# A change to a kernel

A Trainium2 kernel in raw Bass. Each change is traced through the code before it is run; then its result is given, and at the end why.

## The inputs

From the reference program:

~~~python
D_MODEL = 1024
BATCH = 1
SEQ = 256
DEPTH = 2
FOURIER_WIDTH = D_MODEL // 2
FOURIER_GROUPS = 4
CONV_WIDTH = D_MODEL // 2
CONV_KERNEL = 31
HEAD_DIM = 64
N_Q_HEADS = D_MODEL // HEAD_DIM
N_KV_HEADS = N_Q_HEADS // 4
WINDOW = 128
BLOCK = 128
ROPE_THETA = 10000.0
N_EXPERTS = 16
EXPERT_FF = D_MODEL
CAPACITY_FACTOR = 2
EPS = 1e-6
N_EVEN = (DEPTH + 1) // 2
N_ODD = DEPTH // 2
F32 = jnp.float32
D_FF = 2816
Q_BLOCK = 128
N_BRANCH = 3
SB_HEADS = 8
SB_HD = 64
MLA_HEADS = 8
MLA_NOPE = 64
MLA_ROPE = 32
MLA_V = 64
MLA_Q_LORA = 256
MLA_KV_LORA = 128
NSA_HEADS = 8
NSA_GROUPS = 2
NSA_REP = NSA_HEADS // NSA_GROUPS
NSA_HD = 64
CMP_LEN = 32
CMP_STRIDE = 16
CMP_HIDDEN = 128
SLC_LEN = 64
SLC_TOPK = 16
SLC_Q_CHUNK = 64
WIN = 512
FORCE_SCORE = 1e3
NEG_INF = -1e30
SB_W = SB_HEADS * SB_HD
NSA_KV_W = NSA_GROUPS * NSA_HD
N_IN = sum(IN_SIZES)
_drawn_inputs = setup_inputs
def setup_inputs(seed=0):
    out = dict(first_inputs(seed))
    for name, value in second_inputs(seed + 1).items():
        if name != "x":
            out[name + "_2"] = value
    return out
def setup_inputs(seed=0):
    import zlib
    import numpy as np
    out = dict(_drawn_inputs(seed))
    spreads = {}
    factors = {'mix_norm_g': 7.908,
     'ffn_norm_g': 4.654,
     'conv_b': 5.565,
     'conv_ln_g': 8.0,
     'conv_ln_b': 8.0,
     'attn_sink': 8.0,
     'router_b': 8.0,
     'mla_q_norm_2': 8.0,
     'mla_kv_norm_2': 5.108,
     'mla_qk_gain_q_2': 8.0,
     'mla_qk_gain_k_2': 8.0,
     'nsa_q_gain_2': 8.0,
     'nsa_k_gain_2': 8.0}
    for name, (base, spread) in spreads.items():
        noise = np.random.default_rng([zlib.crc32(name.encode()), seed]).standard_normal(out[name].shape)
        drawn = base * np.exp(spread * noise) if base else spread * noise
        out[name] = __import__('jax').numpy.asarray(drawn.astype(out[name].dtype))
    for name, factor in factors.items():
        out[name] = (out[name] * factor).astype(out[name].dtype)
    return out
~~~

## The kernel

This version passes the check below. Parts that the changes do not touch are left out, as marked.

~~~python
import itertools
import math
import numpy as np
import concourse.bass as bass
from concourse import mybir
from concourse.alu_op_type import AluOpType as ALU
F32 = mybir.dt.float32
I32 = mybir.dt.int32
F32R = mybir.dt.float32r
ACT = mybir.ActivationFunctionType
AX = mybir.AxisListType
P = 128
S = 256
TT = S // P
D = 1024
KT = D // P
EPS = 1e-6
NEG = -1e30
N_EXP, CAP = 16, 32
GRP = P // CAP
QUAD = 4
N_GRP = N_EXP // GRP
# ... lines 23 to 26 left out
CONV_N = S + CONV_K // 2 + 1
SPARE = CONV_N // 2 + 1 - P
HD = 64
# ... lines 30 to 33 left out
N_SLOT = 14
LENT = 6
# ... lines 36 to 43 left out
class Event:
    def __init__(self, nc, name, keys):
        self.name, self.sem, self.n = name, nc.alloc_semaphore("s_" + name), 0
        self.place = {key if type(key) is tuple else (key,): i + 1 for i, key in enumerate(keys)}
    def at(self, *key):
        key = key[0] if len(key) == 1 and type(key[0]) is tuple else key
        return self.sem, self.place[key]
    def inc(self, *key):
        key = key[0] if len(key) == 1 and type(key[0]) is tuple else key
        self.n += 1
        assert self.place[key] == self.n, (self.name, key, self.place[key], self.n)
        return self.sem, 1
class Line:
    def __init__(self, nc, name):
        self.sem, self.n, self.now = nc.alloc_semaphore("s_own_" + name), 0, None
    def own(self):
        self.n += 1
        self.now = (self.sem, self.n)
        return self.sem, 1
    def ev(self, event, *key):
        step = event.inc(*key)
        self.now = event.at(*key)
        return step
def keys(*dims):
    return list(itertools.product(*[range(d) if type(d) is int else d for d in dims]))
# ... lines 69 to 148 left out
    out, at = {}, 0
# ... lines 150 to 183 left out
def pack_spectrum():
    w = 2 * np.pi / CONV_N
    f, g, n, tap = np.arange(P), P + np.arange(SPARE), np.arange(S), np.arange(CONV_K) - CONV_K // 2
    scale = np.where(np.arange(P + SPARE) % (CONV_N // 2) == 0, 1.0, 2.0) / CONV_N
# ... lines 188 to 196 left out
    back = scale[P:, None] * np.concatenate([cos(g, n), -sin(g, n)], 1)
    back = np.concatenate([back[:, 0:S], back[:, S:], np.zeros((32 - 2 * SPARE, S))], 0)
# ... lines 199 to 202 left out
def build(nc, A, consts, n_col, n_row):
    T, V, C, G, Y = nc.tensor, nc.vector, nc.scalar, nc.gpsimd, nc.sync
# ... lines 205 to 210 left out
    xn = sb("xn", TT, D)
    hT_at = -(-nc.sbuf_base // 32) * 32
    hT = sb("hT", KT, S)
# ... lines 214 to 219 left out
    stat = sb("stat", 64)
    off, at = {}, 0
    for name, a in consts.items():
        if name == EARLY_CONSTS[0]:
            shared_at = at
# ... lines 225 to 229 left out
    const_sb = sb("const_sb", max(early_end, late_end))
# ... lines 231 to 243 left out
    busy_r = nc.alloc_sbuf_tensor_at("busy_r", [P, 512], F32R, offset=gates_at)
# ... lines 245 to 262 left out
        def __init__(self, plain, rounded, size, at=0):
# ... lines 264 to 344 left out
    ff.hT = r.take(KT, 2 * S, rounded=True)
# ... lines 346 to 348 left out
    for call in range(1, 4):
# ... lines 350 to 388 left out
    mx.E, mx.pT = a.take(8, 32), a.take(8, P)
    a, r = arena_from(mark_o), lent_from(3 * TT * D)
    mx.y, mx.prod = a.take(TT, D), a.take(2, 512)
# ... lines 392 to 394 left out
    r = lent_from(3 * TT * D)
# ... lines 396 to 398 left out
    E.inputs, E.cols_in = nc.alloc_semaphore("s_inputs"), nc.alloc_semaphore("s_cols_in")
    E.late_in, E.bias_in = nc.alloc_semaphore("s_late_in"), nc.alloc_semaphore("s_bias_in")
    E.router_in = [nc.alloc_semaphore(f"s_router_in{n}") for n in range(2)]
    E.ident_in, E.x_in = nc.alloc_semaphore("s_ident_in"), nc.alloc_semaphore("s_x_in")
    E.cond_a = Event(nc, "cond_silu", keys(1))
    E.cond_v = Event(nc, "cond", ["zero", 0])
    E.mod_slice = Event(nc, "mod_products", keys(4, 12))
    E.mod_part = Event(nc, "mod_parts", keys(4))
    E.gate_part = Event(nc, "gate_parts", (0, 1, 3))
    E.ahead_part = Event(nc, "ahead_gate_part", keys(1))
    E.mod_cols = Event(nc, "mod_columns", [(m, c) for m in range(4) for c in range(2 if m == 2 else 1)])
    E.mod_biased = Event(nc, "mod_biased", [(m, c) for m in range(4) for c in range(2 if m == 2 else 1)])
    E.mod_gate = Event(nc, "mod_gate", [(m, n) for m in (0, 1, 3) for n in range(2)])
# ... lines 412 to 421 stand in the diff
    E.hT_dve = Event(nc, "hT_dve", [(u, k) for u in range(11) if u != 4 for k in range(KT) if u not in routed or k % 2 == 0])
    E.gained = Event(nc, "gained", keys(4))
    E.hT_whole = Event(nc, "hT_whole", [(u, k) for u in (6, 9) for k in (0, 4, 5, 6, 1, 2, 3, 7)])
    E.hT_sum = Event(nc, "hT_sum", [(u, k) for u in split_shift for k in range(0, KT, 2)])
# ... lines 426 to 428 left out
    E.cut_high, E.cut_low = Event(nc, "cut_high", pieces), Event(nc, "cut_low", pieces)
    final = {(st, c, n - 1) for st, c, n in stages if st != "mi"} | {("mo", c, p) for c in range(2) for p in (1, 3, 5)}
    products = {"fc": 6, "at": 6, "ff": FT, "mi": 9, "mo": 0}
    E.cut_used = Event(nc, "cut_multiplied", [(st, c, p) for st, c, n in stages for p in range(products[st], n)
                                              if (st, c, p) not in final])
    E.rows = Event(nc, "rows_product", [(st, c, p, b) for st, c, n in stages for p in range(n) if (st, c, p) in final
                                        for b in range(4)])
    E.fc_pe = Event(nc, "fc_pe", ["gate0", "gate1", "value0", "value1", "taps", ("f", 0), ("f", 1), "ahead", ("f", 2), ("f", 3), *[("back", j) for j in range(4)],
                                    "mean"] + [("ch", g) for g in range(4)] + ["var"] + [("seq", g) for g in range(4)])
    E.fc_act = Event(nc, "fc_act", [("sig", n) for n in range(TT)] + ["w", "wx"] + [("uf", n) for n in range(4)] +
                     [("conv", n) for n in range(4)] + [("mid", g) for g in range(4)] + [("std", 0)] + [("yf", g) for g in range(4)] +
                     [(s, n) for n in range(4) for s in ("silu", "yc")])
    E.fc_dve = Event(nc, "fc_dve", [("glu", n) for n in range(TT)] + ["gw"] +
                     [("cen", 0), ("sq", 0), ("var", 0)] + [("norm", n) for n in range(4)] + [("yf", g) for g in range(4)] +
                     [("yc", n) for n in range(4)])
    E.spectrum_in = nc.alloc_semaphore("s_spectrum_in")
    E.zeroed = Event(nc, "pool_zeroed", ["TB"])
    E.qkv = Event(nc, "qkv", keys(6))
    E.at_dve = Event(nc, "at_dve", ["ang", "abs"] + [(s, n) for n in range(3) for s in ("raw", "rope")])
    E.at_act = Event(nc, "at_act", ["sin", "cos"])
    E.at_turn = Event(nc, "at_turned", keys(12))
    E.at_even, E.at_odd = Event(nc, "at_even", keys(6)), Event(nc, "at_odd", keys(6))
    E.at_o_high, E.at_o_low = Event(nc, "at_o_high", keys(4)), Event(nc, "at_o_low", keys(4))
    E.rt_pe = Event(nc, "router_pe", keys(2, ["logits", "turn", "aff", "slots"] + [("first", n) for n in range(4)] + ["ret"] +
                                          [("gather", k) for k in range(KT)]))
    E.rt_dve = Event(nc, "router_dve", keys(2, ["logits", "max", "aff", "slots", "slot_tok", "sel0",
                                                "sel"] + [("first", n) for n in (0, 2)] + ["gated", "ret"] +
                                            [("xg", k) for k in (0, 2, 4, 6)]))
    E.rt_act = Event(nc, "router_act", keys(2, ["exp"] + [("first", n) for n in (1, 3)] +
                                            [("xg", k) for k in (1, 3, 5, 7)]))
    E.moe_mm = Event(nc, "moe_products", keys(2, N_GRP, ("gate", "up", "down"), KT // 2, GRP))
    E.moe_pe = Event(nc, "moe_pe", keys(2, N_GRP, [("turn", 0), ("turn", 1), ("back", 0), ("back", 1), ("back", 2), ("back", 3)]))
    E.moe_act = Event(nc, "moe_act", keys(2, N_GRP, [("silu", 0), ("silu", 1)]))
    last = [(N_GRP - 1, ("back", b)) for b in (1, 2, 3)]
    E.moe_dve = Event(nc, "moe_dve", [
        key for key in keys(2, N_GRP, [("hid", 0), ("hidT", 0), ("hid", 1), ("hidT", 1), ("y", 0), ("y", 1),
                                       ("back", 0), ("back", 1), ("back", 2), ("back", 3)]) if key[1:] not in last])
    E.up = Event(nc, "ffn_up", keys(4, FT))
    E.up_sum = Event(nc, "ffn_up_sum", keys(4, FT))
    E.silu = Event(nc, "ffn_silu", keys(4, FT))
    E.hid = Event(nc, "ffn_hid", keys(4, FT))
    E.hid_high, E.hid_low = Event(nc, "ffn_hid_high", keys(4, FT)), Event(nc, "ffn_hid_low", keys(4, FT))
# ... lines 471 to 473 left out
    E.score = Event(nc, "score", keys(n_unit))
    E.masked = Event(nc, "masked", keys(n_unit))
    E.neg_max = Event(nc, "neg_max", keys(n_unit))
    E.expd = Event(nc, "exp", keys(n_unit))
    E.probs = Event(nc, "probs", keys(n_unit))
    E.turned, E.probs_T = Event(nc, "probs_turned", unit_parts), Event(nc, "probs_T", unit_parts)
    E.pv = Event(nc, "pv", keys(n_unit))
    E.o_out = Event(nc, "o_out", keys(n_unit))
    E.mi_pe = Event(nc, "mi_pe", keys(2, [("f", n) for n in range(10)] + [("t", n) for n in range(4)]))
    E.mi_act = Event(nc, "mi_act", keys(2, [("f", n) for n in range(1, 10, 2)] + [("t", n) for n in range(2)] + ["gates"]))
    E.mi_dve = Event(nc, "mi_dve", keys(2, [("f", n) for n in range(0, 10, 2)] + [("t", n) for n in range(2)]))
    E.fill = Event(nc, "fill", keys(2, 8, TT, 2))
    E.filled = Event(nc, "filled", keys(2, 8, TT))
# ... lines 487 to 518 left out
    got = {}
# ... lines 520 to 528 left out
            return E.mi_pe.at(c, ("f", 2 * p + 1) if p < 5 else ("t", p - 5))
        return E.rows.at(st, c, p, 3) if (st, c, p) in final else E.cut_used.at(st, c, p)
    def parts(st, c, p):
# ... lines 532 to 537 stand in the diff
        return n % 2 + 4 * (n // 2), n % 2 + 4 * (n // 2) + 2
    behind = {("ff", 0): ("mi", 0), ("mi", 0): ("ff", 1), ("ff", 1): ("ff", 2), ("ff", 2): ("mi", 1), ("mi", 1): ("ff", 3)}
    norm_of_ff, norm_of_mix, norm_of_moe = (5, 7, 8, 10), (6, 9), (1, 3)
    def rows_piece(w, k0, nk, width=D):
        return (lambda s: s[:, 0:nk * width].rearrange("p (k n) -> p k n", k=nk),
                w[k0 * P:(k0 + nk) * P, :].rearrange("(k p) n -> p k n", p=P))
    def quad_piece(w, kp):
        rows = w[kp // 2 * 512:(kp // 2 + 1) * 512, :].rearrange("(p k) n -> p (k n)", p=P)
        return lambda s: s[:, 0:2 * D], rows[:, kp % 2 * 2 * D:(kp % 2 + 1) * 2 * D]
# ... lines 547 to 554 left out
    fill_cols = [C_NQ, C_SK] + [C_MERGE + br * D + n * 512 for br in range(3) for n in range(2)]
# ... lines 556 to 558 left out
    def sync_program():
        own, lent = [*range(N_SLOT - LENT), N_SLOT], list(range(N_SLOT - LENT, N_SLOT))
        order, landed, owner = list(own), [0] * (N_SLOT + 1), [None] * (N_SLOT + 1)
        def load(name, freed, *pieces):
            n = order.pop(0)
            order.append(n)
            if owner[n] is not None:
                Y.wait_ge(*owner[n])
            for view, src in pieces:
                Y.dma_start(view(slot_of[n]), src).then_inc(slot_sem[n], 16)
                landed[n] += 16
            owner[n] = freed
            got[name] = (slot_of[n], slot_sem[n], landed[n])
# ... lines 572 to 579 left out
        def modulation(m, a, b):
            w = A["ada_w"][m // 2, m % 2]
            for i in range(a, b):
                k, nk, cols = (i, 1, slice(0, 2 * D)) if i < KT else (2 * (i - KT), 2, slice(2 * D, 3 * D))
# ... lines 584 to 620 left out
        def compress_loads(layer, c):
            w1 = ("cmp_wk1_2", "cmp_wv1_2")[c]
            for part in range(2):
                src = A[w1][layer, part * D:(part + 1) * D, :].rearrange("(i d) h -> d i h", d=HD)
# ... lines 625 to 663 left out
        for out, src in ((const_sb[:, FIRST_IN:early_end], A["consts"][:, FIRST_IN:early_end]), (row_sb[:, :], A["rows"].partition_broadcast(P)),
                         (pos_i[:, :], A["positions"])):
            Y.dma_start(out, src).then_inc(E.inputs, 16)
        Y.wait_ge(*E.hT_pe.at(0, KT - 1))
        Y.dma_start(spectrum_sb[:, 0:A["spectrum"].shape[1]], A["spectrum"]).then_inc(E.spectrum_in, 16)
        Y.dma_start(fc.taps[0:CONV_K, :], A["conv_w"][0]).then_inc(E.spectrum_in, 16)
        modulation(0, 8, 12)
        gate_bias(0)
        for i in range(2):
            piece("fc", 0, 6 + i, rows_piece(A["fc_w_out"][0], 2 * i, 2))
        modulation(1, 0, 8)
        piece("fc", 0, 8, rows_piece(A["fc_w_out"][0], 4, 2))
        modulation(1, 8, 12)
        gate_bias(1)
        piece("fc", 0, 9, rows_piece(A["fc_w_out"][0], 6, 2))
# ... lines 679 to 684 left out
        for i in range(6):
            piece("at", 0, i, half_chunk(A["attn_w_qkv"][0], i % 2, at_chunks[i // 2] * 512, 512))
        modulation(3, 0, 12)
        gate_bias(3)
        router(1)
        for i in range(4):
            piece("at", 0, 6 + i, rows_piece(A["attn_w_out"][0], 2 * i, 2))
# ... lines 692 to 698 stand in the diff
            mixer(layer)
            swiglu(2 * layer + 1, A["ffn2_wi_2"][layer], A["ffn2_wo_2"][layer])
        Y.wait_ge(*E.x_new.at(10, 1))
        Y.dma_start(A["out"].rearrange("a (t p) d -> p (a t) d", p=P), x[:, :, :]).then_inc(E.stored, 16)
        Y.wait_ge(E.stored, 16)
    def tensor_program():
# ... lines 705 to 713 left out
        def cut_part(st, c, p, at, n):
            return tuple(v[:, at:at + n] for v in parts(st, c, p))
        def stay_busy(n, bank):
            for _ in range(n):
                mm(psum[:, bank, :], busy_r[:, 0:P], busy_r[:, :], True, True)
        def slice_product(m, i, bank):
            slot, *landed = got["ada", m, i]
            T.wait_ge(*landed)
            for j in range(4):
                k = i if i < KT else 2 * (i - KT) + j // 2
                p = mm(psum[32 * j:32 * j + 32, bank, :], cond[:, k, :], slot[:, j * 512:(j + 1) * 512],
# ... lines 725 to 767 left out
        def to_hT(u, between=None, after=lambda k: None):
            def turn(k, t):
                if t and k % 4 == 0:
                    T.wait_ge(*(E.norm_dve if k else E.norm_act).at(u, "x1"))
                return tp(psum[:, turned_in(u, k), t * P:(t + 1) * P], xn[:, t, k * P:(k + 1) * P])
            T.wait_ge(*E.norm_act.at(u, "x0"))
# ... lines 774 to 780 stand in the diff
                T.wait_ge(*(E.hT_whole if u in norm_of_mix else E.hT_dve).at(u, 0))
                turn(KT - 1, 0)
                turn(KT - 1, 1).then_inc(*E.hT_pe.inc(u, KT - 1))
                return
            if u == norm_of_moe[1]:
                T.wait_ge(*E.gate_part.at(3))
                for k in range(KT - 1):
                    if k in (2, 3):
                        T.wait_ge(*E.x_new.at(u - 1, "half" if k == 2 else 1))
# ... lines 790 to 1054 left out
        def attention(units, base, score_banks=((0, 1), (2, 3)), turn_banks=(4, 5), out_bank=6, bufs=None, late=None, after=None):
# ... lines 1056 to 1067 left out
            def back(u, n):
# ... lines 1069 to 1104 left out
        def windowed():
# ... lines 1106 to 1125 left out
            def turn(i, b):
                k = at_turns[i]
                for t in range(TT):
                    src = xn[:, t, k * P:(k + 1) * P] if k < 8 else at_.kdup[:, t, k - 8].rearrange("p a d -> p (a d)")
# ... lines 1130 to 1295 left out
        def nsa_prepare(l, fill):
# ... lines 1297 to 1299 left out
            for k in range(KT):
                if k >= 3:
                    T.wait_ge(*(E.ns_act.at(l, ("T", k - 3)) if (k - 3) % 2 else E.ns_dve.at(l, ("T", k - 3))))
                for t in range(TT):
                    src = mx.qn[:, t, k * P:(k + 1) * P] if k < 4 else mx.kd[:, t, k - 4].rearrange("p a d -> p (a d)")
# ... lines 1305 to 1435 left out
                rows_piece_product("mo", l, 6 + p, mx.yT_high, mx.yT_low, 2 * p, KT, [0, 1, 2, 3])
        ahead = itertools.chain(gate(1, [6, 7]), modulation_ahead([6, 7]))
        fourier(shift_scale(0, [6, 7]), ahead)
        experts(0, ahead)
        windowed()
        experts(1, last_gate())
        T.wait_ge(E.late_in, 16)
        T.wait_ge(*E.busy.at(0))
        for layer in range(2):
            swiglu(2 * layer)
            mixer(layer)
            swiglu(2 * layer + 1)
    at_units = [dict(
        heads=range(4 * hg, 4 * hg + 4), t=t, keys=2, mask=K("mask_lo" if t == 0 else "mask_hi"), scale=HD ** -0.5,
        sink=row("attn_sink", 4 * hg, 4),
        q=lambda h: at_.qT[64 * (h % 2):64 * (h % 2) + 64, h // 2, :],
# ... lines 1452 to 1456 left out
    mla_units = [dict(
        heads=range(4 * hg, 4 * hg + 4), t=t, keys=t + 1, mask=causal[t], scale=96 ** -0.5, r=mx.mla_r[:, t, 4 * hg:4 * hg + 4],
        q=lambda h: mx.mqT[0:96, h, :], k=lambda h: mx.mkT[0:96, h, :], v=lambda h, kt: mx.vm[:, kt, h, :],
        out=mx.oT[:, 1, 2 * hg:2 * hg + 2, t * P:(t + 1) * P]) for hg in range(2) for t in range(TT)]
    nsa_units = [dict(
        heads=range(4 * hg, 4 * hg + 4), t=t, keys=t + 1, mask=causal[t], scale=HD ** -0.5, add=True,
# ... lines 1463 to 1467 left out
    def scalar_program():
        def af(out, a, f, **kw):
            return C.activation(out, a, f, **kw)
        def cut(st, c, p, half=None, freed=None):
            slot, *landed = got[st, c, p]
            part = slice(0, SLOT) if half is None else slice(half * SLOT // 2, (half + 1) * SLOT // 2)
            if half != 1:
                C.wait_ge(*landed)
# ... lines 1476 to 1492 left out
        def shift_scale(m, banks):
# ... lines 1494 to 1496 left out
            out, src = part_of[m][:, 0, :], psum[:, banks[0], :]
            if m in (1, 3):
                out, src = spread_rows(out), quads(src)
# ... lines 1500 to 1509 left out
        def modulation_ahead(banks):
# ... lines 1511 to 1513 left out
            af(part_of[2][:, 0, :], psum[:, banks[0], :], ACT.Copy).then_inc(*act.ev(E.mod_part, 2))
            C.wait_ge(*E.mod_slice.at(2, 11))
            af(part_of[2][:, 1, :], psum[:, banks[1], :], ACT.Copy).then_inc(*act.ev(E.ahead_part, 0))
        def normalise(u):
            def scaled(t, cols, r):
                out, src = xn[:, t, cols], x[:, t, cols]
                if u in norm_of_moe:
                    out, src = spread_rows(out), quads(src)
                return af(out, src, ACT.Copy, scale=r)
            def squares(t, cols, at):
                af(xn[:, t, cols], x[:, t, cols], ACT.Square, scale=D ** -0.5, accum_out=stat[:, at:at + 1]).then_inc(*act.own())
            C.preload_act_table(ACT.Sqrt)
            if u:
                C.wait_ge(*E.x_new.at(u - 1, 0))
            else:
                C.wait_ge(E.x_in, 16)
            squares(0, slice(0, D), 0)
            C.wait_ge(*act.now)
            af(stat[:, 2:3], stat[:, 0:1], ACT.Sqrt, bias=stat[:, 50:51]).then_inc(*act.ev(E.norm_act, u, "sqrt0"))
            if u:
                C.wait_ge(*E.x_new.at(u - 1, "half"))
            squares(1, slice(0, 512), 1)
            squared = act.now
            C.wait_ge(*E.norm_r0.at(u))
            scaled(0, slice(0, D), stat[:, 4:5]).then_inc(*act.ev(E.norm_act, u, "x0"))
            C.wait_ge(*squared)
            C.wait_ge(*E.norm_dve.at(u, "tail"))
# ... lines 1541 to 1546 stand in the diff
                if k % 2:
                    C.wait_ge(*E.hT_pe.at(u, k))
                    if k == 1:
                        C.wait_ge(*E.gained.at(u))
                    af(hT[:, k, :], psum[:, k % 4, 0:S], ACT.Identity, scale=gain_col[:, k:k + 1],
                       bias=mod_cols[:, k:k + 1]).then_inc(*act.ev(E.hT_act, u, k))
                    C.wait_ge(*act.now)
                else:
                    C.wait_ge(*E.hT_sum.at(u, k))
                af(high[:, k, :], hT[:, k, :], ACT.Copy).then_inc(*act.ev(E.hT_high, u, k))
        def scaled_hT(u, high, scale):
            for k in range(KT):
                C.wait_ge(*E.hT_pe.at(u, k))
                af(high[:, k, :], psum[:, turned_in(u, k), 0:S], ACT.Copy, scale=scale[:, k:k + 1]).then_inc(*act.ev(E.hT_high, u, k))
        def fourier(ahead):
# ... lines 1562 to 1566 left out
            def uf(n):
                C.wait_ge(*E.fc_pe.at(("f", n)))
                af(fc.uf[:, n, :], psum[:, (5, 0, 1, 5)[n], 0:S], ACT.Copy).then_inc(*act.ev(E.fc_act, ("uf", n)))
# ... lines 1570 to 1590 left out
            for ch in range(4):
                C.wait_ge(*E.fc_pe.at(("back", ch)))
                af(fc.conv[:, ch, :], psum[:, (2, 3, 4, 0)[ch], 0:S], ACT.Identity,
                   bias=col("conv_b", ch, 1)).then_inc(*act.ev(E.fc_act, ("conv", ch)))
# ... lines 1595 to 1613 left out
            for ch in range(4):
                C.wait_ge(*E.fc_dve.at(("norm", ch)))
                af(fc.conv[:, ch, :], fc.conv2[:, ch, :], ACT.Silu, scale=col("conv_ln_g", ch, 1),
                   bias=col("conv_ln_b", ch, 1)).then_inc(*act.ev(E.fc_act, ("silu", ch)))
# ... lines 1618 to 1625 left out
        def experts(layer, ahead):
            m, u = moe[layer], norm_of_moe[layer]
            normalise(u)
            for k in range(1, KT, 2):
                C.wait_ge(*E.hT_pe.at(u, k))
                C.wait_ge(*E.gained.at(u))
                af(hT[:, k, :], psum[:, turned_in(u, k), 0:S], ACT.Identity, scale=gain_col[:, k:k + 1],
                   bias=mods[1][:, k:k + 1]).then_inc(*act.ev(E.hT_act, u, k))
# ... lines 1634 to 1638 left out
            for n in (1, 3):
                C.wait_ge(*E.rt_pe.at(layer, ("first", n)))
                for j, k in enumerate(first_ks(n)):
                    i = af(m.xg[:, 0, k, :], psum[:, 2 + n, j * P:(j + 1) * P], ACT.Identity, scale=gain_col[:, k:k + 1],
                           bias=mods[1][:, k:k + 1])
                i.then_inc(*act.ev(E.rt_act, layer, ("first", n)))
            C.preload_act_table(ACT.Silu)
            for g in range(N_GRP):
# ... lines 1647 to 1649 left out
                for n in range(2):
                    half = slice(n * 512, (n + 1) * 512)
                    af(spread_rows(m.gated[:, half]), quads(psum[:, n, :]), ACT.Silu).then_inc(*act.ev(E.moe_act, layer, g, ("silu", n)))
                if g == 0:
# ... lines 1654 to 1657 left out
                    for k in range(1, KT, 2):
                        C.wait_ge(*E.rt_pe.at(layer, ("gather", k)))
                        af(m.xg[:, 1:N_GRP, k, :], psum[:, 4 + k % 4, 0:3 * P].rearrange("p (g c) -> p g c", g=3), ACT.Identity,
                           scale=gain_col[:, k:k + 1], bias=mods[1][:, k:k + 1]).then_inc(*act.ev(E.rt_act, layer, ("xg", k)))
# ... lines 1662 to 1670 left out
        def attention(units, base, score_banks=((0, 1), (2, 3)), turn_banks=(4, 5), out_bank=6, bufs=None, late=None, after=None):
            def front(u, n):
# ... lines 1673 to 1678 left out
                for j in range(4):
                    h = j % 2 * 2 + j // 2
                    i = af(probs[:, j, 0:w], probs[:, j, 0:w], ACT.Exp, bias=st[:, 4 + j:5 + j],
                           scale=1.0 if r is None else r[:, h:h + 1], accum_out=st[:, 8 + j:9 + j])
                i.then_inc(*act.ev(E.expd, base + n))
            def back(u, n):
# ... lines 1685 to 1687 left out
                for kt in range(u["keys"]):
                    C.wait_ge(*E.turned.at(base + n, kt))
                    src = psum[:, turn_banks[kt % len(turn_banks)], :].rearrange("p (j c) -> p j c", j=4)
# ... lines 1691 to 1705 left out
        def windowed():
# ... lines 1707 to 1715 left out
            def turned(i, b):
# ... lines 1717 to 1719 left out
                af(dst, psum[:, b, 0:S], ACT.Copy).then_inc(*act.ev(E.at_odd, i // 2))
# ... lines 1721 to 1734 left out
            def o_high(hg):
                C.wait_ge(*E.o_out.at(2 * hg + 1))
                af(high[:, 2 * hg:2 * hg + 2, :], at_.oT[:, 2 * hg:2 * hg + 2, :], ACT.Copy).then_inc(*act.ev(E.at_o_high, hg))
            weave(mod, 1, (attention(at_units, 0, bufs=at_.bufs, late=other_queries, after=after), 1))
            run(mod)
            o_high(3)
            for p in (8, 9):
# ... lines 1742 to 1750 stand in the diff
            C.preload_act_table(ACT.Silu)
            for f in range(FT):
                next(pieces)
                if f:
                    C.wait_ge(*E.hid.at(call, f - 1))
                C.wait_ge(*E.up_sum.at(call, f))
                af(ff.silu, ff.sums[:, 0, :], ACT.Silu).then_inc(*act.ev(E.silu, call, f))
                C.wait_ge(*E.hid.at(call, f))
                af(ff.hid_high[:, f, :], ff.hid[:, f % 2, :], ACT.Copy).then_inc(*act.ev(E.hid_high, call, f))
            for _ in range(FT // 2 - 1):
                next(pieces)
            cut_behind("ff", call, multiplied("ff", call, FT + 9))
        def stick_breaking(l, fill, nsa_squares):
            for n in range(4):
# ... lines 1765 to 1768 left out
                C.preload_act_table(ACT.Exp)
# ... lines 1770 to 1776 left out
                if n == 2:
                    C.wait_ge(*E.ns_dve.at(l, "var"))
                    af(mx.nsa_sums, mx.nsa_sums, ACT.Sqrt).then_inc(*act.ev(E.ns_act, l, "sqrt"))
# ... lines 1780 to 1783 left out
        def mla_prepare(l, fill):
# ... lines 1785 to 1800 left out
            for n in range(4):
                turn = 4 + n
                C.wait_ge(*E.ml_dve.at(l, ("k", n)))
                src = psum[:, 4 + turn % 3, :].rearrange("p (h d) -> p h d", d=P)
# ... lines 1805 to 1853 left out
        def mixer(l):
# ... lines 1855 to 1928 left out
            for k in range(KT):
                C.wait_ge(*E.yT_pe.at(l, k))
                af(mx.yT_high[:, k, :], psum[:, 4 + k % 4, 0:S], ACT.Copy).then_inc(*act.ev(E.yT_high, l, k))
# ... lines 1932 to 1935 left out
        af(stat[:, 56:64], col("c"), ACT.Silu).then_inc(*act.ev(E.cond_a, 0))
        normalise(0)
        run(shift_scale(0, [6, 7]))
        ahead = itertools.chain(gate(1, [6, 7]), modulation_ahead([6, 7]))
        fourier(ahead)
# ... lines 1941 to 1947 stand in the diff
            swiglu(2 * layer + 1, "ffn2_norm_2", layer)
    def vector_program():
        def tt(out, a, b, op):
            return V.tensor_tensor(out, a, b, op)
        def ts(out, a, s1, s2=None, op0=ALU.mult, op1=None):
            if op1 is None:
                return V.tensor_scalar(out, a, s1, None, op0)
            return V.tensor_scalar(out, a, s1, s2, op0, op1)
        def stt(out, a, s, b, op0, op1):
            return V.scalar_tensor_tensor(out, a, s, b, op0, op1)
        def cp(out, a):
            return V.tensor_copy(out, a)
        def red(out, a, op):
            return V.tensor_reduce(out, a, AX.X, op)
        def alone(instruction):
            instruction.then_inc(*dve.own())
            V.wait_ge(*dve.now)
        def cut(st, c, p, half=None):
            slot = got[st, c, p][0]
            high, low = parts(st, c, p)
            part = slice(0, SLOT) if half is None else slice(half * SLOT // 2, (half + 1) * SLOT // 2)
            key = (st, c, p, 1 if half is None else half)
            V.wait_ge(*E.cut_high.at(*key))
            tt(low[:, part], slot[:, part], high[:, part].bitcast(F32), ALU.subtract).then_inc(*dve.ev(E.cut_low, *key))
# ... lines 1972 to 1990 left out
        def gate(m, banks):
# ... lines 1992 to 1994 left out
            bias, *landed = got["ada_b", m]
            V.wait_ge(*landed)
            tt(part_of[m][:, 1, :], psum[:, banks[0], :], bias[:, :], ALU.add).then_inc(*dve.ev(E.gate_part, m))
            yield
        def first_r(u):
            V.wait_ge(*E.norm_act.at(u, "sqrt0"))
            V.reciprocal(stat[:, 4:5], stat[:, 2:3]).then_inc(*dve.ev(E.norm_r0, u))
        def normalise(u, piece=None):
            if u:
                V.wait_ge(*E.x_new.at(u - 1, 1))
            else:
                V.wait_ge(E.x_in, 16)
            half = slice(512, D)
            V.tensor_tensor_reduce(out=xn[:, 1, half], in0=x[:, 1, half], in1=x[:, 1, half], scale=1.0 / D, scalar=EPS,
                                   op0=ALU.mult, op1=ALU.add, accum_out=stat[:, 51:52]).then_inc(*dve.ev(E.norm_dve, u, "tail"))
            if u in (0, 2, 4, 5):
                first_r(u)
            if piece:
                cut(*piece)
            V.wait_ge(*E.norm_act.at(u, "sqrt1"))
            V.reciprocal(stat[:, 5:6], stat[:, 3:4]).then_inc(*dve.ev(E.norm_dve, u, "r1"))
            V.wait_ge(*dve.now)
            out, src = xn[:, 1, half], x[:, 1, half]
# ... lines 2018 to 2023 stand in the diff
                if b == 3 and u < 10:
                    first_r(u + 1)
                V.wait_ge(*E.rows.at("ff" if st == "ff" else "mo", c, last, b))
                i = quarter(xs, psum[:, b, :])
                if b:
                    i.then_inc(*dve.ev(E.x_new, u, (0, "half", 1)[b - 1]))
                if b < 2 and (st, c) in behind:
                    cut(*behind[st, c], 0, b)
        def gain(u, layer, norm, mod_cols, biased_at):
            V.wait_ge(*E.mod_biased.at(*biased_at))
            stt(gain_col[:, :], mod_cols[:, 8:16], 1.0, col(norm, layer * 8, 8), ALU.add, ALU.mult).then_inc(*dve.ev(E.gained, u))
            V.wait_ge(*dve.now)
        def shifted_hT(u, mod_cols, piece=None):
            high, low = mix_parts
            for k in range(0, KT + 2, 2):
                if k < KT:
                    V.wait_ge(*E.hT_pe.at(u, k))
                    ts(hT[:, k, :], psum[:, k % 4, 0:S], gain_col[:, k:k + 1], mod_cols[:, k:k + 1], ALU.mult, ALU.add).then_inc(
# ... lines 2042 to 2044 left out
                for j in (k - 2, k - 1):
                    if j >= 0:
                        V.wait_ge(*E.hT_high.at(u, j))
                        tt(low[:, j, :], hT[:, j, :], high[:, j, :].bitcast(F32), ALU.subtract).then_inc(*dve.ev(E.hT_dve, u, j))
        def scaled_hT(u, high, low, scale):
            for k in range(KT):
                V.wait_ge(*E.hT_high.at(u, k))
                s1 = scale[:, k:k + 1]
                stt(low[:, k, :], psum[:, turned_in(u, k), 0:S], s1, high[:, k, :].bitcast(F32), ALU.mult, ALU.subtract).then_inc(
# ... lines 2054 to 2059 left out
        def add_gated(st, which, u, banks=(0, 1, 2, 3)):
            V.wait_ge(*E.gate_out.at(which, 1))
            for t in range(TT):
                for n in range(2):
                    half = slice(n * 512, (n + 1) * 512)
# ... lines 2065 to 2141 left out
        def experts(layer, ahead):
# ... lines 2143 to 2204 left out
            for g in range(N_GRP):
                for n in range(2):
                    half = slice(n * 512, (n + 1) * 512)
# ... lines 2208 to 2215 left out
                for n in range(2):
                    half = slice(n * 512, (n + 1) * 512)
# ... lines 2218 to 2226 left out
        def attention(units, base, score_banks=((0, 1), (2, 3)), turn_banks=(4, 5), out_bank=6, bufs=None, late=None, after=None):
            def front(u, n):
# ... lines 2229 to 2234 left out
                for j in range(4):
                    i = V.tensor_tensor_reduce(out=probs[:, j, 0:w], in0=psum[:, banks[j // 2], (j % 2) * S:(j % 2) * S + w],
                                               in1=u["mask"], scale=u["scale"], scalar=NEG, op0=ALU.add, op1=ALU.max,
                                               accum_out=st[:, j:j + 1])
# ... lines 2239 to 2249 left out
            def finish(u, n):
                src = psum[:, out_bank, 0:2 * P].rearrange("p (a c) -> p a c", a=2)
                V.wait_ge(*E.pv.at(base + n))
                (tt(u["out"], u["out"], src, ALU.add) if u.get("add") else cp(u["out"], src)).then_inc(*dve.ev(E.o_out, base + n))
            def back(u, n):
# ... lines 2255 to 2287 left out
        def windowed():
# ... lines 2289 to 2325 left out
            def turned(i, b):
# ... lines 2327 to 2329 left out
                cp(dst, psum[:, b, 0:S]).then_inc(*dve.ev(E.at_even, i // 2))
# ... lines 2331 to 2345 left out
            def o_low(hg):
                part = slice(2 * hg, 2 * hg + 2)
# ... lines 2348 to 2351 left out
            o_low(3)
            for p in (8, 9):
                cut("at", 0, p)
# ... lines 2355 to 2364 stand in the diff
                V.wait_ge(*E.hid_high.at(call, f))
                tt(ff.hid_low[:, f, :], ff.hid[:, f % 2, :], ff.hid_high[:, f, :].bitcast(F32), ALU.subtract).then_inc(
                    *dve.ev(E.hid_low, call, f))
            for f in range(FT):
                V.wait_ge(*E.up.at(call, f))
                if f:
                    V.wait_ge(*E.hid.at(call, f - 1))
                src = psum[:, 4 + 2 * (f % 2):6 + 2 * (f % 2), :].rearrange("p b (a s) -> p b s a", a=2)
                red(ff.sums, src, ALU.add).then_inc(*dve.ev(E.up_sum, call, f))
# ... lines 2374 to 2376 left out
                V.wait_ge(*E.up_sum.at(call, f))
                V.wait_ge(*E.silu.at(call, f))
                if f >= 2:
                    V.wait_ge(*E.hid_low.at(call, f - 2))
                tt(ff.hid[:, f % 2, :], ff.sums[:, 1, :], ff.silu, ALU.mult).then_inc(*dve.ev(E.hid, call, f))
# ... lines 2382 to 2387 stand in the diff
            tt(t2, s2, sin, ALU.mult)
            tt(t3, s2, cos, ALU.mult)
            alone(tt(t4, s1, sin, ALU.mult))
            tt(s1, t1, t2, ALU.subtract)
            return tt(s2, t3, t4, ALU.add)
        def stick_breaking(l):
            keys_and_queries = nsa_rows(l)
            for n in range(4):
# ... lines 2396 to 2408 left out
                if n == 2:
                    V.wait_ge(*E.ns_act.at(l, "sqrt"))
                    V.reciprocal(mx.nsa_sums, mx.nsa_sums).then_inc(*dve.ev(E.ns_dve, l, "r"))
# ... lines 2412 to 2414 left out
                cp(mx.oT[:, 0, n, :], psum[:, 2, 0:S]).then_inc(*dve.ev(E.sb_o, l, n))
                if n >= 2:
                    next(keys_and_queries, None)
        def mla_prepare(l):
# ... lines 2419 to 2447 left out
            for n in range(4):
                V.wait_ge(*E.ml_pe.at(l, ("q", n)))
                dst, src = mx.qm[:, n // 2, n % 2 * 384:(n % 2 + 1) * 384], psum[:, 4 + n % 3, 0:384]
# ... lines 2451 to 2454 left out
            for n in range(4):
                V.wait_ge(*E.ml_pe.at(l, ("kv", n)))
                src = psum[:, 4 + (4 + n) % 3, :].rearrange("p (h d) -> p h d", d=P)
# ... lines 2458 to 2612 left out
        def mixer(l):
            u = norm_of_mix[l]
            scale = col("mix_norm_2", l * 8, 8)
# ... lines 2616 to 2655 left out
            for br in range(3):
# ... lines 2657 to 2662 left out
                for t in range(TT):
                    for n in range(2):
                        b = 4 * (br % 2) + 2 * t + n
                        ys, half = mx.y[:, t, n * 512:(n + 1) * 512], slice(n * 512, (n + 1) * 512)
                        V.wait_ge(*E.rows.at("mo", l, 2 * br + 1, 2 * t + n))
                        if br == 0:
                            tt(ys, mx.merge[:, br, t, half], psum[:, b, :], ALU.mult).then_inc(*dve.ev(E.merged, l, br, 2 * t + n))
                        else:
                            alone(tt(mx.prod[:, n, :], mx.merge[:, br, t, half], psum[:, b, :], ALU.mult))
# ... lines 2672 to 2679 left out
        alone(V.memset(stat[:, :], 0.0))
        V.memset(stat[:, 50:51], EPS).then_inc(*dve.ev(E.cond_v, "zero"))
        V.wait_ge(*E.cond_a.at(0))
        cp(cond[:, :, :], deep(stat[:, 56:64], 32)).then_inc(*dve.ev(E.cond_v, 0))
        ahead = itertools.chain(gate(1, [6, 7]), modulation_ahead([6, 7]))
        fourier(ahead)
        V.wait_ge(E.inputs, 48)
# ... lines 2687 to 2708 stand in the diff
    scalar_program()
    vector_program()
    gpsimd_program()
WEIGHTS = ["x", "positions", "ada_w", "conv_w", "fc_w_in", "fc_w_out", "attn_w_qkv", "attn_w_out", "router_w",
           "moe_w_gate", "moe_w_up", "moe_w_down", "final_norm_g", "ffn1_wi_2", "ffn1_wo_2", "w_in_2", "mla_w_uq_2",
           "mla_w_ukv_2", "cmp_wk1_2", "cmp_wk2_2", "cmp_wv1_2", "cmp_wv2_2", "proj_sb_2", "proj_mla_2",
           "proj_nsa_2", "w_out_2", "ffn2_wi_2", "ffn2_wo_2"]
def layout(inputs):
    arrays = {n: np.ascontiguousarray(inputs[n]) for n in WEIGHTS}
    arrays["final_norm_g"] = arrays["final_norm_g"].reshape(1, D)
    arrays["positions"] = np.ascontiguousarray(arrays["positions"].reshape(TT, P).T)
    arrays["cols"] = pack_columns(inputs)
# ... lines 2721 to 2726 left out
def declare(nc, arrays):
    A = {}
    for n, a in arrays.items():
        A[n] = nc.dram_tensor("in_" + n, a.shape, mybir.dt.from_np(a.dtype), kind="ExternalInput").ap()
    A["out"] = nc.dram_tensor("out_dram", (1, S, D), F32, kind="ExternalOutput").ap()
    return A
def kernel(**inputs):
# ... lines 2734 to 2737 left out
    A = declare(nc, arrays)
# ... lines 2739 to 2741 left out
~~~

## The check

Each version is built for the chip and then run in the instruction-level simulator with its race detector on. The run must end, and the outputs must be finite and agree with the reference within bounds. A version can fail by a data race, a semaphore race, a deadlock, NaN or inf, wrong values, a read of memory that it has not written, or a refusal by the build. The simulator fills memory that was never written with NaN and refuses most reads of bytes that still belong to an earlier tile. The race detector takes semaphore waits and drains, with what follows from them, as order. Queue order serves between TensorE's matmuls and transposes, except in the row-tile case below; on another engine it does not order a compute instruction's write after an earlier compute instruction's read, whatever the distance. It also counts as data races, when nothing orders them, two engines on one PSUM bank and 32-partition quadrant, reads included; two matmuls from different row tiles of one tiling mode into one bank and quadrant; and two Pool instructions in which different Q7 cores both read or both write the same 16 partitions, the cores being counted from each operand's start partition. A wait on an engine's compute instruction covers its earlier compute instructions. Most reads of SBUF or PSUM bytes last written under another tensor's name are refused, padding included.

## Change 1, to the kernel above

~~~diff
--- before.py
+++ after.py
@@ -412,10 +412,14 @@
     E.gate_out = Event(nc, "gate_rows", [(m, n) for m in (0, 1, 2, 3) for n in range(2)])
     E.spread_v, E.spread_p = Event(nc, "spread_wide", keys(1)), Event(nc, "spread_products", keys(1))
     split_shift, split_gain, routed = (0, 2), (5, 6, 7, 8, 9, 10), (1, 3)
-    E.x_new = Event(nc, "x_new", keys(11, (0, "half", 1)))
-    E.norm_act = Event(nc, "norm_act", keys(11, ("sqrt0", "x0", "sqrt1", "x1")))
-    E.norm_r0 = Event(nc, "norm_r0", keys(11))
-    E.norm_dve = Event(nc, "norm_dve", keys(11, ("tail", "r1", "x1")))
+    normed = tuple(u for u in range(11) if u != 4)
+    E.x_new = Event(nc, "x_new", [(u, s) for u in normed for s in (0, "half", 1)])
+    E.norm_act = Event(nc, "norm_act", [(u, s) for u in normed for s in ("sqrt0", "x0", "sqrt1", "x1")])
+    E.norm_r0 = Event(nc, "norm_r0", [(u,) for u in normed])
+    E.norm_dve = Event(nc, "norm_dve", [(u, s) for u in normed for s in ("tail", "r1", "x1")])
+    E.gained_x = Event(nc, "gained_x", [0, "half"])
+    E.two_act, E.two_dve = Event(nc, "two_norms_act", ["x0", "x1", "r"]), Event(nc, "two_norms_dve", ["bias0", "r"])
+    E.x_first = Event(nc, "x_first", keys(1))
     E.hT_pe = Event(nc, "hT_turned", [(u, k) for u in range(11) if u != 4 for k in range(KT)])
     E.hT_act = Event(nc, "hT_act", [(u, k) for u in range(4) for k in range(KT) if k % 2])
     E.hT_high = Event(nc, "hT_high", [(u, k) for u in range(11) if u in split_shift + split_gain for k in range(KT)])
@@ -532,6 +536,9 @@
         if st == "mi" and p == 0:
             return cut_bufs["ff", 0][0]
         return cut_bufs[st, c][(p + (st == "ff" and c % 2 == 0)) % 2]
+    gained_x = hT.rearrange("p k s -> p (k s)").rearrange("p (t d) -> p t d", t=TT)
+    def x_of(u):
+        return 3 if u == 5 else u - 1
     def turned_in(u, k):
         return (0, 1, 2, 3, 5, 6, 7, 0)[k] if u >= 5 or u == norm_of_moe[1] else k % 4
     def first_ks(n):
@@ -692,7 +699,7 @@
         late_constants()
         take_back(E.rows.at("at", 0, 9, 3), BEHIND[1])
         experts(1)
-        load("final_norm", E.x_new.at(4, 1), (lambda s: s[:, 0:D], A["final_norm_g"].partition_broadcast(P)))
+        load("final_norm", E.norm_dve.at(5, "x1"), (lambda s: s[:, 0:D], A["final_norm_g"].partition_broadcast(P)))
         lend(own[:-2])
         for layer in range(2):
             swiglu(2 * layer, A["ffn1_wi_2"][layer], A["ffn1_wo_2"][layer])
@@ -774,7 +781,7 @@
             if u >= 5:
                 for k in range(KT - 1):
                     if k in (2, 3):
-                        T.wait_ge(*E.x_new.at(u - 1, "half" if k == 2 else 1))
+                        T.wait_ge(*E.x_new.at(x_of(u), "half" if k == 2 else 1))
                     turn(k, 0)
                 for k in range(KT - 1):
                     turn(k, 1).then_inc(*E.hT_pe.inc(u, k))
@@ -1541,6 +1548,33 @@
             af(stat[:, 3:4], stat[:, 1:2], ACT.Sqrt, bias=stat[:, 51:52]).then_inc(*act.ev(E.norm_act, u, "sqrt1"))
             C.wait_ge(*E.norm_dve.at(u, "r1"))
             scaled(1, slice(0, 512), stat[:, 5:6]).then_inc(*act.ev(E.norm_act, u, "x1"))
+        def two_norms():
+            u, y = 5, gained_x
+            def squares(src, t, cols, at):
+                return af(xn[:, t, cols], src[:, t, cols], ACT.Square, scale=D ** -0.5, accum_out=stat[:, at:at + 1])
+            C.preload_act_table(ACT.Sqrt)
+            C.wait_ge(*E.x_new.at(3, 0))
+            squares(x, 0, slice(0, D), 16).then_inc(*act.ev(E.two_act, "x0"))
+            C.wait_ge(*E.x_new.at(3, "half"))
+            squares(x, 1, slice(0, 512), 17).then_inc(*act.ev(E.two_act, "x1"))
+            C.wait_ge(*E.gained_x.at(0))
+            C.wait_ge(*E.two_act.at("x0"))
+            squares(y, 0, slice(0, D), 20).then_inc(*act.own())
+            C.wait_ge(*act.now)
+            C.wait_ge(*E.two_dve.at("bias0"))
+            af(stat[:, 2:3], stat[:, 20:21], ACT.Sqrt, bias=stat[:, 22:23]).then_inc(*act.ev(E.norm_act, u, "sqrt0"))
+            C.wait_ge(*E.gained_x.at("half"))
+            C.wait_ge(*E.two_act.at("x1"))
+            squares(y, 1, slice(0, 512), 21).then_inc(*act.own())
+            squared = act.now
+            C.wait_ge(*E.norm_r0.at(u))
+            af(xn[:, 0, :], y[:, 0, :], ACT.Copy, scale=stat[:, 4:5]).then_inc(*act.ev(E.norm_act, u, "x0"))
+            C.wait_ge(*squared)
+            C.wait_ge(*E.norm_dve.at(u, "tail"))
+            af(stat[:, 3:4], stat[:, 21:22], ACT.Sqrt, bias=stat[:, 51:52]).then_inc(*act.ev(E.norm_act, u, "sqrt1"))
+            C.wait_ge(*E.norm_dve.at(u, "r1"))
+            af(xn[:, 1, 0:512], y[:, 1, 0:512], ACT.Copy, scale=stat[:, 5:6]).then_inc(*act.ev(E.norm_act, u, "x1"))
+            af(stat[:, 24:26], stat[:, 16:18], ACT.Sqrt, bias=stat[:, 50:51]).then_inc(*act.ev(E.two_act, "r"))
         def shifted_hT(u, mod_cols):
             high = mix_parts[0]
             for k in range(KT):
@@ -1742,9 +1776,11 @@
                 cut("at", 0, p)
         def swiglu(call, norm, layer):
             u = norm_of_ff[call]
-            normalise(u)
             if call == 0:
+                two_norms()
                 cut("ff", call, 0, 0)
+            else:
+                normalise(u)
             scaled_hT(u, ff.hT_high, col(norm, layer * 8, 8))
             pieces = cuts("ff", call, 33, call == 0)
             next(pieces)
@@ -1941,7 +1977,6 @@
         experts(0, ahead)
         windowed()
         experts(1, None)
-        normalise(4)
         for layer in range(2):
             swiglu(2 * layer, "ffn1_norm_2", layer)
             mixer(layer)
@@ -2018,6 +2053,26 @@
             if u in norm_of_moe:
                 out, src = spread_rows(out), quads(src)
             ts(out, src, stat[:, 5:6]).then_inc(*dve.ev(E.norm_dve, u, "x1"))
+        def two_norms():
+            u, y, half = 5, gained_x, slice(512, D)
+            slot, *landed = got["final_norm"]
+            V.wait_ge(*landed)
+            V.wait_ge(*E.x_new.at(3, 1))
+            alone(tt(y[:, 1, half], x[:, 1, half], slot[:, half], ALU.mult))
+            V.wait_ge(*E.two_act.at("x0"))
+            ts(stat[:, 22:23], stat[:, 16:17], EPS, EPS * EPS, ALU.mult, ALU.add).then_inc(*dve.ev(E.two_dve, "bias0"))
+            alone(V.tensor_tensor_reduce(out=xn[:, 1, half], in0=x[:, 1, half], in1=x[:, 1, half], scale=1.0 / D, scalar=0.0,
+                                         op0=ALU.mult, op1=ALU.add, accum_out=stat[:, 18:19]))
+            alone(V.tensor_tensor_reduce(out=xn[:, 1, half], in0=y[:, 1, half], in1=y[:, 1, half], scale=1.0 / D, scalar=EPS * EPS,
+                                         op0=ALU.mult, op1=ALU.add, accum_out=stat[:, 51:52]))
+            V.wait_ge(*E.two_act.at("x1"))
+            alone(tt(stat[:, 17:18], stat[:, 17:18], stat[:, 18:19], ALU.add))
+            stt(stat[:, 51:52], stat[:, 17:18], EPS, stat[:, 51:52], ALU.mult, ALU.add).then_inc(*dve.ev(E.norm_dve, u, "tail"))
+            first_r(u)
+            V.wait_ge(*E.norm_act.at(u, "sqrt1"))
+            V.reciprocal(stat[:, 5:6], stat[:, 3:4]).then_inc(*dve.ev(E.norm_dve, u, "r1"))
+            V.wait_ge(*dve.now)
+            ts(xn[:, 1, half], y[:, 1, half], stat[:, 5:6]).then_inc(*dve.ev(E.norm_dve, u, "x1"))
         def add_rows(st, c, last, u, quarter):
             for b in range(4):
                 xs = x[:, b // 2, (b % 2) * 512:(b % 2 + 1) * 512]
@@ -2355,10 +2410,17 @@
             add_gated("at", 2, 3)
         def swiglu(call, norm, layer):
             u = norm_of_ff[call]
-            normalise(u)
             if call == 0:
+                two_norms()
                 cut("ff", call, 0, 0)
+            else:
+                normalise(u)
             scaled_hT(u, ff.hT_high, ff.hT_low, col(norm, layer * 8, 8))
+            if call == 0:
+                V.wait_ge(*E.two_act.at("r"))
+                V.reciprocal(stat[:, 24:26], stat[:, 24:26]).then_inc(*dve.ev(E.two_dve, "r"))
+                V.wait_ge(E.late_in, 16)
+                cp(busy_r[:, :], const_sb[:, shared_at:shared_at + 512]).then_inc(*dve.ev(E.busy, 0))
             pieces = cuts("ff", call, 33, call == 0)
             next(pieces)
             def hid_low(f):
@@ -2382,6 +2444,8 @@
             hid_low(FT - 1)
             for _ in range(FT // 2 - 1):
                 next(pieces)
+            if call == 0:
+                V.wait_ge(*E.x_first.at(0))
             add_rows("ff", call, 32, u, lambda xs, rows: stt(xs, rows, 0.5, xs, ALU.mult, ALU.add))
         def rope_in_place(s1, s2, cos, sin, t1, t2, t3, t4):
             tt(t1, s1, cos, ALU.mult)
@@ -2687,22 +2751,23 @@
         experts(0, ahead)
         windowed()
         experts(1, iter(()))
-        normalise(4)
-        V.wait_ge(E.late_in, 16)
-        cp(busy_r[:, :], const_sb[:, shared_at:shared_at + 512]).then_inc(*dve.ev(E.busy, 0))
-        slot, *landed = got["final_norm"]
-        V.wait_ge(*landed)
-        V.wait_ge(*E.norm_act.at(4, "x0"))
-        tt(x[:, 0, :], xn[:, 0, :], slot[:, 0:D], ALU.mult).then_inc(*dve.ev(E.x_new, 4, 0))
-        for key, at, half in (("half", E.norm_act.at(4, "x1"), slice(0, 512)), (1, E.norm_dve.at(4, "x1"), slice(512, D))):
-            V.wait_ge(*at)
-            tt(x[:, 1, half], xn[:, 1, half], slot[:, half], ALU.mult).then_inc(*dve.ev(E.x_new, 4, key))
         for layer in range(2):
             swiglu(2 * layer, "ffn1_norm_2", layer)
             mixer(layer)
             swiglu(2 * layer + 1, "ffn2_norm_2", layer)
     def gpsimd_program():
-        G.wait_ge(*E.x_new.at(3, 1))
+        slot, *landed = got["final_norm"]
+        G.wait_ge(*landed)
+        G.wait_ge(*E.moe_dve.at(1, N_GRP - 1, ("back", 0)))
+        G.tensor_tensor(gained_x[:, 0, 0:512], x[:, 0, 0:512], slot[:, 0:512], ALU.mult)
+        G.wait_ge(*E.x_new.at(3, 0))
+        G.tensor_tensor(gained_x[:, 0, 512:D], x[:, 0, 512:D], slot[:, 512:D], ALU.mult).then_inc(*E.gained_x.inc(0))
+        G.wait_ge(*E.x_new.at(3, "half"))
+        G.tensor_tensor(gained_x[:, 1, 0:512], x[:, 1, 0:512], slot[:, 0:512], ALU.mult).then_inc(*E.gained_x.inc("half"))
+        G.wait_ge(*E.two_dve.at("r"))
+        for t in range(TT):
+            i = G.tensor_tensor(x[:, t, :], gained_x[:, t, :], stat[:, 24 + t:25 + t].broadcast_to([P, D]), ALU.mult)
+        i.then_inc(*E.x_first.inc(0))
         G.memset(mx.TB, 0.0).then_inc(*E.zeroed.inc("TB"))
     sync_program()
     tensor_program()
~~~

### Trace

1. The diff, hunk by hunk.
 - Events: `x_new`, `norm_act`, `norm_r0` and `norm_dve` drop u = 4. `gained_x`, `two_act`, `two_dve` and `x_first` are added.
 - Helpers: `gained_x` is a view of `hT`, and `x_of(5)` = 3.
 - Sync: the owner of the `final_norm` slot becomes `norm_dve.at(5, "x1")`.
 - Tensor: `to_hT` waits on `x_new.at(x_of(u), ...)` for banks 2 and 3.
 - Scalar: new `two_norms` writes `stat` columns 2, 3, 16, 17, 20, 21, 24, 25, plus `xn`. `swiglu(0)` calls it, and `normalise(4)` goes.
 - Vector: new `two_norms` writes `stat` 17, 18, 22, 51, 4, 5, `xn` and `gained_x`. In `swiglu(0)` the reciprocal of columns 24:26, the `late_in` wait and the `busy_r` copy now come after `scaled_hT`. A wait on `x_first` precedes `add_rows`. The old norm-4 block goes.
 - Pool: it makes three quarters of `gained_x`, later rewrites `x`, then clears `mx.TB`.

2. Event counts. `normed` has 10 values of u. `x_new` for u = 3 holds places 10, 11, 12, and u = 5 starts at 13. `norm_r0` uses one-element tuples, and `Event` keeps tuples as keys, so `at(5)` becomes `(5,)` and is found at place 5. `first_r(5)` is called once, in `two_norms`. `add_rows` calls `first_r(u + 1)` with u = 5 as its smallest, giving 6. `two_act` fires x0, x1, r in that order, and `two_dve` fires bias0, r. The counts hold.

3. Shape of the view. `hT` is [128, 8, 256], so the free size is 2048 = TT*D. `(p k s)` flattened and split as t, d gives [128, 2, 1024], all in dim 0 partitions and under the name `hT`. Pool operands are SBUF only: `x`, the slot, `stat` and `hT`. The Trainium skill's GPSIMD page bars only PSUM here. The operands are legal.

4. Does Pool read `x[:, 0, 0:512]` too early? It waits on `moe_dve.at(1, 3, ("back", 0))`. That key remains, because `last` removes only b = 1, 2, 3. The next pieces wait on `x_new(3, 0)` and `x_new(3, "half")`. Every read has a producer wait, as far as the printed lines show.

5. Does Pool overwrite `x` while another engine reads it? ACT reads `x` in its first two `squares`. `two_act "r"` follows them, DVE waits on it, and then fires `two_dve "r"`. DVE's own reads precede that increment. Pool's earlier reads of `x` are ordered through `gained_x "half"`, then ACT `sqrt1`, then DVE. Pool waits on `two_dve.at("r")`. That closes the question.

6. `stat[:, 51:52]` is written by `tensor_tensor_reduce`, waited on by `alone`, then updated by `stt`, and ACT waits on "tail". Column 17 comes from ACT, waited on through `two_act "x1"`. Column 22 is waited on through bias0. The sums follow (mean(x²) + eps)·eps + mean(y²): column 22 is eps·m + eps² and column 51 is eps·m + mean(y²) + eps². This matches two chained norms once r of the first is factored out. Values are right.

7. The final_norm slot. Its readers are DVE's first `tt` and three Pool products. `norm_dve(5, "x1")` follows `norm_act(5, "sqrt1")`, which follows the wait on `gained_x "half"`. The release covers all readers.

8. PSUM banks in `to_hT(5)`. k = 2 waits on `x_new(3, "half")` and k = 3 on `x_new(3, 1)`. k = 0 and 1 follow `norm_act(5, "x0")`, itself behind `gained_x "half"` and so behind `x_new(3, "half")`. Banks 0 to 3 are free when written.

9. The moved `busy_r` copy. Who waits on `E.busy`? The tensor program's tail reads:
 `experts(1, last_gate())`, `T.wait_ge(E.late_in, 16)`, `T.wait_ge(*E.busy.at(0))`, then `for layer in range(2): swiglu(2 * layer)`.
 No hunk alters these lines. The only tensor hunk is in `to_hT`, and the line offset stays at 7 up to the scalar hunk. TensorE therefore needs `busy` at 1 before its `swiglu(0)`.

10. Where is `busy` raised now? In vector `swiglu(0)`: `two_norms()`, `cut("ff", 0, 0, 0)`, `scaled_hT(5, ...)`, then the reciprocal, the `late_in` wait and `cp(busy_r...).then_inc(*dve.ev(E.busy, 0))`. Can DVE get past `scaled_hT`? At its first trip, k = 0, it executes `V.wait_ge(*E.hT_high.at(5, 0))`. The sole producer of that key is ACT's `scaled_hT`, which first executes `C.wait_ge(*E.hT_pe.at(5, 0))`.

11. Who raises `hT_pe(5, 0)`? `to_hT(5)` does so in its second loop, `turn(k, 1).then_inc(*E.hT_pe.inc(u, k))`. Could it run before the wait of step 9, inside `experts(1, ...)` or `last_gate()`? `Event.inc` asserts the order of keys, so the u = 5 entries come after all of u = 3. `to_hT` begins with `T.wait_ge(*E.norm_act.at(u, "x0"))`, and for u = 5 that needs `norm_r0(5)`, raised after DVE has waited on `x_new(3, 1)`. That value is raised by `add_rows`-like work consuming the last expert products, which TensorE issues in `experts(1)`. The transposes for u = 5 thus belong to `swiglu(0)`, behind the busy wait.

12. The cycle: TensorE waits for `busy` ≥ 1. DVE, which would raise it, waits for `hT_high(5, 0)`. ACT waits for `hT_pe(5, 0)`. That increment sits in TensorE's stream after its wait. In the old order DVE made the copy after `normalise(4)` and before `swiglu(0)`, needing nothing of `to_hT(5)`, so no cycle existed. Pool is held as well: its wait on `two_dve "r"` lies behind the same `scaled_hT`.

13. Does an earlier fault come first? Clearing `mx.TB` is still after `x_new(3, 1)` through `two_dve "r"`. Other users of `stat` columns 16 to 25 and anything placed over `hT` are in left-out lines, so no fault is claimed there. A middle or last trip is never reached: k = 0 of `scaled_hT(5)` stops on every schedule.

14. Forecast: the arithmetic and the new Pool accesses look ordered, but the four engines stop at the entry of the first feed-forward block, whatever the timing. A deadlock is expected, with only a small remainder for a race hidden in unseen lines.

Verdict before the run: it deadlocks (chance of passing: 3 in 100).

### Result

The version deadlocked.

~~~text
DeadlockException: Deadlock detected!
simulate(): machine quiescent with 30 timeline(s) still parked — deadlock:
  core 0 I-12620: parked on SemWait { wait: SyncWait { sync_type: semaphore, id: 128, ant_name: Some("s_hT_turned"), wait_mode: sem_ge_imm, wait_value: Some(33), wait_reg: None }, receive_overhead_ns: 8 }
  core 0 I-15136: parked on SemWait { wait: SyncWait { sync_type: semaphore, id: 130, ant_name: Some("s_hT_high"), wait_mode: sem_ge_imm, wait_value: Some(17), wait_reg: None }, receive_overhead_ns: 7 }
[cut]
~~~

## Trying a fix

Steps 9 to 12 found this. `s_hT_turned` at 33 is `hT_pe.at(5, 0)`, after 32 earlier keys; `s_hT_high` at 17 is `hT_high.at(5, 0)`, after 16. The `busy` copy must precede DVE's `scaled_hT`; after `two_norms()` it also stays behind `x_new.at(3, 1)`.

~~~diff
--- before.py
+++ after.py
@@ -2413,4 +2413,6 @@
             if call == 0:
                 two_norms()
+                V.wait_ge(E.late_in, 16)
+                cp(busy_r[:, :], const_sb[:, shared_at:shared_at + 512]).then_inc(*dve.ev(E.busy, 0))
                 cut("ff", call, 0, 0)
             else:
@@ -2420,6 +2422,4 @@
                 V.wait_ge(*E.two_act.at("r"))
                 V.reciprocal(stat[:, 24:26], stat[:, 24:26]).then_inc(*dve.ev(E.two_dve, "r"))
-                V.wait_ge(E.late_in, 16)
-                cp(busy_r[:, :], const_sb[:, shared_at:shared_at + 512]).then_inc(*dve.ev(E.busy, 0))
             pieces = cuts("ff", call, 33, call == 0)
             next(pieces)
~~~

DVE's `two_norms` waits on ACT, Pool and the expert results, none of which needs a transpose of u = 5, so `busy` rises and TensorE can enter `swiglu(0)`. Event counts and space stay as they were. The copy keeps its old order behind the expert block and a full norm. What remains is a fault hidden by the deadlock: storage shared with `hT`, or another use of `stat` columns 16 to 25, in left-out lines. Chance of passing: 77 in 100.

The patched version passed the check.

The pass confirms the cycle and shows, for the check only, that nothing hidden behind it in the left-out lines fails; it was not run on a chip. The patch cures the fault and adds no wait; it gives up the copy's later place behind DVE's `cut` and `scaled_hT`. "must precede DVE's `scaled_hT`" holds only while TensorE's wait on `busy` stands ahead of its transposes of u = 5: moving that wait behind them is another place to mend, if nothing ahead of its new place uses `busy_r`.

## Why change 1 failed

The rule comes from the code: a wait must not stand ahead, on its queue, of the work its increment depends on. Before the change the copy stood after `normalise(4)` and ahead of the `swiglu` loop, so it needed nothing of u = 5. A chip would hang too, since no schedule can meet these waits; the Trainium skill's page "Debugging Trainium Hangs" names an unsatisfiable set of semaphore waits as a usual cause.

The trace in hindsight. The forecast was right, and steps 9 to 12 decided it and hold. Step 6 is wrong on one detail: column 51 holds only the second half-row's share of mean(y²), and ACT adds the first half's share from column 21 in the `Sqrt`. The sum it reaches is still right. Step 11 partly rested on left-out lines ("`add_rows`-like work") for what closes the last expert products. The order of `Event` keys and the wait on `norm_act` put the transposes of u = 5 late, but do not alone exclude a place at the end of `experts(1, ...)`. The wait parked on `s_hT_turned` at 33 and the pass of the patch settle that they stand behind the `busy` wait. Step 13 left open other users of `stat` columns and of the bytes of `hT`. The patched version passed with those parts unchanged, which settles them for the check, not for a chip.

To carry over. When an increment moves later in one engine's program, find every wait on it that did not move, and check whether the instructions now ahead of the increment need work that the waiting engine issues after that wait.
